# A change to a kernel

A Trainium2 kernel in raw Bass. Each change is traced through the code before it is run; then its result is given, and at the end why.

## The inputs

From the reference program:

~~~python
D_MODEL = 1024
BATCH = 1
SEQ = 512
DEPTH = 2
CHUNK = 64
N_META = 16
N_EVEN = (DEPTH + 1) // 2
N_ODD = DEPTH // 2
EPS = 1e-6
D_FF = 4 * D_MODEL
HG_HEADS = 4
HG_K = 128
HG_V = (D_MODEL // 2) // HG_HEADS
HG_KW = HG_HEADS * HG_K
HG_VW = HG_HEADS * HG_V
MLA_HEADS = 4
NOPE = 128
ROPE = 64
V_DIM = (D_MODEL // 2) // MLA_HEADS
QK_DIM = NOPE + ROPE
Q_RANK = 256
KV_RANK = 256
ROPE_THETA = 10000.0
Q_BLOCK = 128
IN_SPLITS = (HG_KW, 2 * HG_KW, 2 * HG_KW + HG_VW, 2 * HG_KW + 2 * HG_VW,
             2 * HG_KW + 2 * HG_VW + Q_RANK, 2 * HG_KW + 2 * HG_VW + Q_RANK + KV_RANK)
IN_COLS = 2 * HG_KW + 2 * HG_VW + Q_RANK + KV_RANK + ROPE
POOL_WINDOWS = (2, 4, 8, 16)
POOL_GROUPS = len(POOL_WINDOWS)
POOL_G = D_MODEL // POOL_GROUPS
DEPTH_2 = 1
N_MEM = 256
N_MIXERS = 3
MIXER_W = D_MODEL
GDN_DK = 128
GDN_DV = 128
GDN_HEADS = MIXER_W // GDN_DV
GDN_KW = GDN_HEADS * GDN_DK
GDN_VW = GDN_HEADS * GDN_DV
GDN_QKV = 2 * GDN_KW + GDN_VW
CONV_K = 4
ML_DQK = 64
def setup_inputs(seed=0):
    out = dict(first_inputs(seed))
    for name, value in second_inputs(seed + 1).items():
        if name != "x":
            out[name + "_2"] = value
    return out
def setup_inputs(seed=0):
    import zlib
    import numpy as np
    out = dict(_drawn_inputs(seed))
    spreads = {}
    factors = {'mlp_norm': 2.962,
     'hgrn_out_norm': 21.592,
     'mla_q_a_norm': 8.0,
     'mla_kv_a_norm': 8.0,
     'q_norm': 8.0,
     'k_norm': 8.0,
     'mem_norm_2': 26.268,
     'norm_pre_mix_2': 2.854,
     'norm_post_mix_2': 27.687,
     'norm_pre_ffn_2': 17.197,
     'norm_post_ffn_2': 37.112,
     'gdn_out_norm_2': 54.472,
     'pool_scale': 3.38}
    for name, (base, spread) in spreads.items():
        noise = np.random.default_rng([zlib.crc32(name.encode()), seed]).standard_normal(out[name].shape)
        drawn = base * np.exp(spread * noise) if base else spread * noise
        out[name] = __import__('jax').numpy.asarray(drawn.astype(out[name].dtype))
    for name, factor in factors.items():
        out[name] = (out[name] * factor).astype(out[name].dtype)
    return out
~~~

## The kernel

This version passes the check below. Parts that the changes do not touch are left out, as marked.

~~~python
import math
from contextlib import ExitStack
import concourse.bass as bass
import numpy as np
from concourse import mybir
F32 = mybir.dt.float32
LNEXP = "natural_log_exp_and_others"
FR = mybir.dt.float32r
U32 = mybir.dt.uint32
ALU = mybir.AluOpType
ACT = mybir.ActivationFunctionType
AXX = mybir.AxisListType.X
P = 128
D = 1024
KT = D // P
META = 16
SEQ = 512
L = META + SEQ
# ... lines 19 to 21 left out
HEADS = 4
NOPE, ROPE, RANK = 128, 64, 256
QK = NOPE + ROPE
# ... lines 25 to 27 left out
LEVELS = 7
MT = 4 * META
UNITS = HEADS * NCH
NMEM = 256
# ... lines 32 to 35 left out
SLOT = 8
NB = 4
BIG = -1.0e30
VEC = {}
_at = 0
for _n, _w in (("mix0", 8), ("mlp0", 8), ("mix1", 8), ("mlp1", 8), ("hg_out", 1), ("cq", 2), ("ckv", 2),
               ("qn", 1), ("qr", 1), ("kn", 1), ("kr", 1), ("pool", 8), ("mem", 8), ("pre_mix", 8), ("post_mix", 8),
               ("pre_ffn", 8), ("post_ffn", 8), ("gdn_out", 1), ("alog", 8), ("dtb", 8), ("conv", 24 * CONV)):
    VEC[_n] = _at
    _at += _w
NVEC = _at
FIRST = [("c%d" % x, 8) for x in range(4)] + [("kr", 4)] + [("z%d" % x, 8) for x in range(3)]
for _h in range(4):
    FIRST += [("qn%d" % _h, 2), ("qr%d" % _h, 1)]
FIRST += [("z3", 8), ("kn0", 2), ("kn1", 2), ("z4", 8), ("kn2", 2), ("kn3", 2)]
# ... lines 51 to 58 stand in the diff
    BLOCK0[_n], TILE0[_n] = _b, _t
# ... lines 60 to 69 stand in the diff
assert len(END_OF) == _t and END_OF[-1] == NBLOCKS
def last_tile(slot):
    return next(t for t, end in enumerate(END_OF) if end >= SLOT * (slot + 1))
ADDS = [7, 7, 6, 7, 6, 6, 0, 6]
SUMS = [1, 1, 1, 1, 1, 1, KT, 1]
# ... lines 75 to 78 left out
def tok(ap, n):
    if n == L:
        return ap.rearrange("p (h t) -> p h t", h=2)
    return ap[:, META:L] if n == SEQ and ap.shape[-1] == L else ap[:, 0:n]
def build(nc, xT, memT, W, vecs_d, masks_d, rope_d, gates_d, out):
    ctx = ExitStack()
    with ctx:
# ... lines 86 to 108 left out
        H = place("H", [P, KT, L], F32)
        u_at = base[0]
        scratch = u_at - NB * 2 * SLOT * P * 4 - KT * L * 4
        UH = place("UH", [P, KT, L], FR)
        UL = place("UL", [P, KT, L], FR)
        R = [place(f"R{c}", [P, L], F32) for c in range(2)]
# ... lines 115 to 117 left out
        vecs = place("vecs", [P, NVEC], F32)
        masks = place("masks", [P, LEVELS + 5, P], F32)
        zero = place("zero", [P, 1], F32)
        eps = place("eps", [P, 1], F32)
# ... lines 122 to 125 left out
        ones = masks[:, LEVELS + 2, :]
# ... lines 127 to 140 left out
        PP, PT, SR, RB = [PP0, PP1], [PT0, PT1], [SR0, SR1], [R[1], R2]
# ... lines 142 to 159 left out
        RL, SB, TD = [RL0, RL1], [SB0, SB1], [SB0, SB1]
        UX, W0, W1, DD0, DD1 = region(S0, ("UX", [P, KT, L], F32), ("W0", [P, 2, L], F32), ("W1", [P, 2, L], F32),
                                      ("DD0", [P, 2, L], F32), ("DD1", [P, 2, L], F32))
        DD = [DD0, DD1]
        END = (16512 + 212000) // 32 * 32
        KM, VMT = region(END - 8192, ("KM", [P, HEADS, NMEM], F32), ("VMT", [P, 2, 512], F32))
# ... lines 166 to 170 left out
        MEM, MSQ, MH, ML, RM, VM = region(
# ... lines 172 to 183 left out
        WU, PTD = region(scratch + 16384, ("WU", [P, 32, P], F32), ("PTD", [P, 32, P], F32))
# ... lines 185 to 187 left out
        KG = [KG0, KG1, KG2]
# ... lines 189 to 191 left out
        YG, RR, YT = [YG0, YG1], [RR0, RR1], [YT0, YT1]
# ... lines 193 to 211 left out
        GA, GS, GC = [GA0, GA1], [GS0, GS1], [GC0, GC1]
        ps = ctx.enter_context(nc.psum_tensor("ps", [P, 8, 512], F32))
# ... lines 214 to 218 left out
        tile_done = sem("tile_done")
        evac = [sem(f"evac{c}") for c in range(2)]
        consts_in, vecs_in, rope_in = sem("consts_in"), sem("vecs_in"), sem("rope_in")
        x_in = [sem(f"x_in{c}") for c in range(4)]
        zero_set = sem("zero_set")
        h_final, sq_done, sq_added = sem("h_final"), sem("sq_done"), sem("sq_added")
        sq_summed, r_ready = sem("sq_summed"), sem("r_ready")
        uh_done, u_done, r2_done = sem("uh_done"), sem("u_done"), sem("r2_done")
# ... lines 227 to 236 left out
        N = {n: sem(n) for n in ("mem_sq", "mem_sum", "mem_r", "mem_hi", "mem_lo", "mem_vt", "mem_vtc", "dd",
                                 "conv", "conv_silu", "ab", "ab_row", "ab_in", "ab_hi", "ab_lo", "ab_x", "ab_ln", "ab_g", "ab_exp",
                                 "l2_sq", "l2_sum", "l2_r", "l2_done", "ma_s", "ma_o",
                                 "ma_end", "om_hi", "om_lo", "y_t", "f_silu", "f_hh",
                                 "f_hid", "y_out")}
# ... lines 242 to 244 left out
        def psum(t, n, m=P):
            b = 2 * (t % 2)
            return ps[0:m, b:b + 2, 0:HALF] if n == L else ps[0:m, b, 0:n]
# ... lines 248 to 250 left out
        def evacuated(t):
            return evac[t % 2], t // 2 + 1 + FREE
# ... lines 253 to 255 left out
        def _(sp):
            sp.dma_start(H[:, 0:2, :], xT[:, 0:2, :]).then_inc(x_in[0], 16)
            sp.dma_start(vecs[:, :], vecs_d).then_inc(vecs_in, 16)
            sp.dma_start(raw[0][:, :, :], W[0]).then_inc(raw_in[0], 16)
            for c in range(1, 4):
                sp.dma_start(H[:, 2 * c:2 * c + 2, :], xT[:, 2 * c:2 * c + 2, :]).then_inc(x_in[c], 16)
# ... lines 262 to 275 left out
            gin, end = BLOCK0["gin"] // SLOT + NB, BLOCK0["wout2"] // SLOT + NB
# ... lines 277 to 280 left out
            sp.dma_start(spill, H[:, :, META:L]).then_inc(x_in[0], 16)
            for s in range(gin, end):
                refill(s, tile_done, TILE0["gin"] + s - gin + 1)
            sp.wait_ge(G["o"], 8)
            sp.dma_start(H[:, :, META:L], spill).then_inc(x_in[1], 16)
# ... lines 286 to 289 left out
            for k in range(KT):
                sp.wait_ge(N["y_out"], k + 1)
                sp.dma_start(out[:, k, :], H[:, k, META:L]).then_inc(out_done, 16)
            sp.wait_ge(out_done, 16 * KT)
        @block.gpsimd
        def _(pool):
            pool.memset(zero[:, :], 0.0).then_inc(zero_set, 1)
            pool.memset(eps[:, :], EPS).then_inc(zero_set, 1)
            pool.wait_ge(zero_set, 2)
            pool.wait_ge(N["ab_in"], 16)
            pool.tensor_tensor(ABH[:, :, :], ABW[:, :, :], zero[:, 0:1].rearrange("p (a b) -> p a b", a=1
                               ).to_broadcast([P, KT, 16]), ALU.add).then_inc(N["ab_hi"], 1)
            pool.wait_ge(N["ab_hi"], 1)
            pool.tensor_tensor(ABL[:, :, :], ABW[:, :, :], ABH[:, :, :].bitcast(F32), ALU.subtract
                               ).then_inc(N["ab_lo"], 1)
            for y in range(2 * HEADS):
# ... lines 306 to 311 stand in the diff
            pool.drain()
            pool.memset(XI[:, :, :].rearrange("p a b -> p (a b)")[:, 0:1024:33], 1.0).then_inc(G["clear"], 1)
            pool.wait_ge(tile_done, TILE0["wout2"])
            for p in range(2):
                for t in (T32, T64, A64, A32):
                    last = pool.memset(t[p][:, :, :], 0.0)
                last.then_inc(G["clear"], 1)
            pool.wait_ge(x_in[1], 32)
            for e in range(KT):
                pool.wait_ge(N["y_t"], e + 1)
                he = H[:, e, META:L]
                pool.tensor_tensor(he, he, GT[e % 2][:, META:L], ALU.add).then_inc(h_final, 1)
        @block.tensor
        def _(pe):
            class Stream:
                pos, tile, slots, tiles = 0, 0, 0, 0
            st = Stream()
            def take():
                s, b = st.pos // SLOT, st.pos % SLOT
                if b == 0:
                    pe.wait_ge(w_lo, s + 1 + st.slots)
                st.pos += 1
                gin = BLOCK0["gin"] <= st.pos - 1 < BLOCK0["wout2"]
# ... lines 335 to 348 left out
            def tile(ks, n, xh, xl, m=P, before=None, mid=None):
                t = st.tile
                pe.wait_ge(evac[t % 2], t // 2 + FREE + st.tiles // 2)
                dst = psum(t, n, m)
                for k in range(ks):
                    if before:
                        before(k)
                    wh, wl = take()
                    if n == L:
                        a, b = tok(xh(k), n), tok(xl(k), n)
                        for h in range(2):
                            mm = passes(dst[:, h, :], wh[:, 0:m], wl[:, 0:m], a[:, h, :], b[:, h, :], k == 0,
                                        k == ks - 1)
                    else:
                        mm = passes(dst, wh[:, 0:m], wl[:, 0:m], tok(xh(k), n), tok(xl(k), n), k == 0, k == ks - 1)
                    if mid and k == ks // 2 - 1:
                        mid()
                mm.then_inc(tile_done, 1)
                st.tile += 1
            def split_input(m):
                return lambda k: pe.wait_ge(u_done, 8 * (m - (m > 5)) + k + 1)
            def norm_sum(m):
                def ones_product(x, start, stop):
                    if m >= 3:
                        return pe.matmul(ps[:, 4, :], ones, x[:, META:L], start=start, stop=stop)
                    for h in range(2):
                        mm = pe.matmul(ps[:, 4 + h, 0:HALF], ones, x[:, h * HALF:(h + 1) * HALF], start=start, stop=stop)
                    return mm
                pe.wait_ge(sq_added, sum(ADDS[:m + 1]))
                mm = ones_product(total(m), True, ADDS[m] == KT - 1)
                if ADDS[m] < KT - 1:
                    pe.wait_ge(sq_done, KT * (m + 1))
                    mm = ones_product(SQ[1], False, True)
                mm.then_inc(sq_summed, 1)
            def norm_part(m, k):
                pe.wait_ge(sq_done, KT * m + k + 1)
                pe.matmul(ps[:, 4, :], ones, SQ[k % 2][:, META:L], start=k == 0, stop=k == KT - 1
                          ).then_inc(sq_summed, 1)
            def u(k):
# ... lines 388 to 393 stand in the diff
                        tile(KT, n, u, ul, before=split_input(m - 1) if j == 0 else None)
                    for e in range(8):
                        def hid_wait(f):
                            if e == 0:
                                pe.wait_ge(hid_done, 32 * layer + 8 * q + f + 1)
# ... lines 399 to 404 stand in the diff
            def columns(ap, c):
                return ap[:, c * P:(c + 1) * P]
            def hgrn_logs_turned(h):
                if h == 0:
                    pe.wait_ge(X["d"], 1)
# ... lines 410 to 416 left out
            def hgrn_decays(h, half):
# ... lines 418 to 426 left out
                mm.then_inc(X["D"], 1)
            def hgrn_sums(h):
# ... lines 429 to 432 left out
                mm.then_inc(X["D"], 1)
# ... lines 434 to 459 left out
            def hgrn_states(h):
# ... lines 461 to 463 left out
                mm.then_inc(X["st"], 1)
# ... lines 465 to 708 left out
            for c in (3, 4):
                pe.wait_ge(*evacuated(FT["vt%d" % c]))
# ... lines 711 to 719 left out
            for x in (14, 15):
                pe.wait_ge(*evacuated(FT["z%d" % x]))
# ... lines 722 to 727 left out
                    if e == 0 and k == HEADS:
                        pe.wait_ge(MX["dve"], 6)
                    if e == 0 and k >= HEADS:
                        pe.wait_ge(X["end"], k - HEADS + 1)
                return hook
# ... lines 733 to 752 stand in the diff
            mm.then_inc(N["mem_vt"], 1)
            mlp(4, SEQ, 1)
            pe.wait_ge(N["mem_vtc"], 1)
            pe.wait_ge(N["ab_lo"], 1)
            for k in range(KT):
                split_input(4)(k)
                mm = passes(ps[0:16, 7, :], ABH[:, k, :], ABL[:, k, :], tok(u(k), SEQ), tok(ul(k), SEQ), k == 0,
                            k == KT - 1)
            mm.then_inc(N["ab"], 1)
            norm_sum(4)
# ... lines 763 to 767 left out
            def gate_sums():
                pe.wait_ge(N["ab_g"], 1)
                pe.matmul(ps[:, 7, 128:160], upper, AB[:, 0, :], start=True, stop=True)
                pe.matmul(ps[:, 7, 160:192], ones, AB[:, 0, :], start=True, stop=True).then_inc(N["ab"], 1)
# ... lines 772 to 781 left out
            def head_norm(y, bank):
# ... lines 783 to 793 left out
                pe.matmul(ps[:, bank, :], ones, SQ[y % 2][:, META:L], start=True, stop=True).then_inc(N["l2_sum"], 1)
# ... lines 795 to 1048 left out
        def _(act):
# ... lines 1050 to 1071 left out
            def hi(m, k, vec):
                g = vecs[:, VEC[vec] + k:VEC[vec] + k + 1]
                c = META if m >= 3 else 0
                act.activation(UH[:, k, c:L], H[:, k, c:L], ACT.Copy, scale=g).then_inc(uh_done, 1)
            class Head:
                slot = 0
            def weights_hi(t, tiles=0, slots=0, to=None):
                to = to or min(END_OF[t] // SLOT + NB, NSLOTS)
                while Head.slot < to:
                    s = Head.slot
                    act.wait_ge(raw_in[s % NB], slots * (16 // NB) + 16 * (s // NB + 1))
                    if s >= NB:
                        act.wait_ge(tile_done, last_tile(s - NB) + 1 + tiles)
                    act.activation(whi[s % NB][:, :, :], raw[s % NB][:, :, :], ACT.Copy).then_inc(w_hi, 1)
                    Head.slot += 1
# ... lines 1087 to 1107 left out
            def c_rstd(x):
                r = (R2, R[1])[x]
                act.wait_ge(M["sum"], 2 * x + 2)
                act.activation(tok(r[:, :], L), ps[:, 4 + 2 * x:6 + 2 * x, 0:HALF], ACT.Ln, bias=eps[:, 0:1],
                               scale=1.0 / RANK)
# ... lines 1113 to 1181 left out
            def exps(x):
# ... lines 1183 to 1187 left out
                act.activation(PP[x % 2][0:n, 0:nk], flat[0:n, 2048:2048 + nk], ACT.Exp, bias=stat[0:n, j:j + 1],
                               scale=QK ** -0.5, accum_out=stat[0:n, 8 + j:9 + j]).then_inc(M["exp"], 1)
            def copies(x):
# ... lines 1191 to 1195 left out
                last = act.activation(PT[x % 2][0:META, 0, 0:n], flat[0:META, 3584 + P:3584 + P + n], ACT.Copy)
                if j:
                    last = act.activation(PT[x % 2][:, 1:j + 1, :].rearrange("p c v -> p (c v)"),
# ... lines 1199 to 1282 left out
            def mla_hi(h):
                act.activation(UH[:, 4 + h, :], QN[:, h, :], ACT.Copy).then_inc(M["oh"], 1)
# ... lines 1285 to 1289 left out
            act.activation(LMH[:, :], ps[0:MT, 6, 0:P], ACT.Copy).then_inc(MX["act"], 1)
# ... lines 1291 to 1294 left out
            act.activation(XM[:, :, :].rearrange("p l t -> p (l t)"), ps[:, 6, 0:5 * MT], ACT.Exp).then_inc(MX["act"], 1)
# ... lines 1296 to 1299 left out
            for h in range(HEADS):
                hgrn_exp_keys(h)
                if h == 1:
# ... lines 1303 to 1305 left out
                    act.activation(MSQR[:, :], MSQR[:, :], ACT.Exp, scale=-0.5).then_inc(MX["act"], 1)
# ... lines 1307 to 1312 left out
                else:
                    meta_done(4)
                    act.activation(KDTZ[:, :, :].rearrange("p h k -> p (h k)"), ps[0:MT, 6, :], ACT.Copy).then_inc(MX["act"], 1)
# ... lines 1316 to 1323 left out
                else:
                    meta_done(5)
                    act.activation(SM[:, :, :].rearrange("p h k -> p (h k)"), ps[:, 6, :], ACT.Copy).then_inc(MX["act"], 1)
# ... lines 1327 to 1335 left out
                if h == 0:
                    meta_done(6)
                    act.activation(MSQR[:, :], ps[:, 7, 0:MT], ACT.Square).then_inc(MX["act"], 1)
# ... lines 1339 to 1341 left out
            act.wait_ge(X["end"], HEADS)
            act.dma_start(MEM[:, :, :], memT).then_inc(x_in[3], 16)
            for e in range(KT):
                weights_hi(TILE0["wout"] + e)
            for t in (6, 7):
# ... lines 1347 to 1352 stand in the diff
                def quarter(i, last, first=False):
                    q, base = i + FQ * layer, i * 16 + b
                    for j in range(8):
                        act.wait_ge(tile_done, base + j + 1)
                        if not (first and layer == 0 and j < 2):
                            act.wait_ge(relu2_done, 8 * q + j - 1)
                        r = tok(RL[j % 2][:, :], n)
                        act.activation(r, psum(odd + j, n), ACT.Relu).then_inc(evac[(odd + j) % 2], 1)
                        act.wait_ge(evac[(odd + j) % 2], i * 8 + (b + j) // 2 + 1 + FREE)
                        act.activation(tok(HH[:, j, :], n), r, ACT.Square).then_inc(hh_done, 1)
# ... lines 1363 to 1370 stand in the diff
                            act.wait_ge(h_final, 8 * layer + e + 1)
                            if m != 2:
                                hi(m, e, {4: "pre_mix"}[m])
                            square(m, e, H[:, e, :])
                first = Head.slot
                quarter(0, False, True)
                Head.slot = first
                with act.Fori(1, FQ - 1) as i:
                    quarter(i, False)
                Head.slot = first
                quarter(FQ - 1, True)
# ... lines 1382 to 1410 stand in the diff
            act.wait_ge(N["ab_x"], 1)
            act.activation(AB[:, 3:5, :], AB[:, 1:3, :], ACT.Abs)
            act.drain()
            act.activation(AB[:, 3:5, :], AB[:, 3:5, :], ACT.Exp, scale=-1.0)
            act.drain()
            act.activation(AB[:, 5, 0:8], vecs[:, VEC["alog"]:VEC["alog"] + 8], ACT.Exp)
            act.activation(AB[:, 3:5, :], AB[:, 3:5, :], ACT.Ln, bias=1.0).then_inc(N["ab_ln"], 1)
# ... lines 1418 to 1420 left out
            def gin_hi(j):
                weights_hi(0, to=min(BLOCK0["gin"] // SLOT + j + NB, BLOCK0["wout2"] // SLOT))
            def head_square(y):
# ... lines 1424 to 1428 left out
                act.activation(SQ[y % 2][:, META:L], QKV[:, x, :], ACT.Square).then_inc(N["l2_sq"], 1)
            def head_rstd(y, bank, to):
# ... lines 1431 to 1434 left out
                act.activation(a, a, ACT.Exp, scale=-0.5).then_inc(N["l2_r"], 1)
# ... lines 1436 to 1443 left out
            def decay(j):
                act.wait_ge(G["gb"], j + 1)
                if j == 0:
                    act.wait_ge(x_in[0], 32)
                for x in range(4):
                    n = 4 * j + x
                    last = act.activation(PTD[:, n, :], ps[:, 6 + j % 2, x * P:(x + 1) * P], ACT.Exp,
                                          bias=SCAL[:, 3, n:n + 1])
                last.then_inc(G["dec"], 1)
# ... lines 1453 to 1459 left out
            act.activation(SCAL[:, 5, :], ps[:, 7, 160:192], ACT.Exp).then_inc(N["ab_exp"], 1)
# ... lines 1461 to 1511 left out
            def exps(h):
# ... lines 1513 to 1515 left out
                for c in range(4):
                    last = act.activation(am_p[h % 2][:, c, :],
                                          ps[:, 2 * (h % 2) + c // 2, NMEM * (c % 2):NMEM * (c % 2 + 1)], ACT.Exp,
                                          bias=am_s[h % 2][:, c:c + 1], scale=P ** -0.5,
# ... lines 1520 to 1524 left out
            def memory_out(h):
                act.wait_ge(N["ma_o"], h + 1)
                act.activation(ZQ[:, 8 + h, :], ps[:, 4, :], ACT.Copy).then_inc(N["ma_end"], 1)
            def keys_out(j, bank):
                c, g = j // 2, j % 2
                act.wait_ge(G["kt"], j + 1)
                for x in range(4):
                    n = 4 * j + x
                    last = act.activation(KG[c][:, 4 * g + x, :], ps[:, bank, x * P:(x + 1) * P], ACT.Copy,
                                          scale=SCAL[:, 4, n:n + 1])
# ... lines 1535 to 1537 left out
            def base(c):
# ... lines 1539 to 1544 left out
                for t, q, to in ((T32, 0, 0), (T32, 2, 32), (T64, 0, 0), (T64, 1, 32)):
                    a = 32 * q
                    last = act.activation(t[p][a:a + 32, :, to:to + 32], pairs(TDG[a:a + 32, :, :], c), ACT.Copy)
# ... lines 1548 to 1550 left out
            def memory_hi(h):
                act.activation(OMH[:, h, :], ZQ[:, 8 + h, :], ACT.Copy).then_inc(N["om_hi"], 1)
# ... lines 1553 to 1592 left out
            def queries_out(c, g):
                act.wait_ge(G["qs"], 2 * (c - 1) + g + 1)
                act.wait_ge(G["on"], 2 * (c - 1) + g + 1)
                for x in range(4):
                    n = 8 * c + 4 * g + x
                    last = act.activation(QS[g][:, x, :], ps[:, 5 + 2 * g, x * P:(x + 1) * P], ACT.Copy,
                                          scale=SCAL[:, 2, n:n + 1])
# ... lines 1600 to 1671 left out
        def _(dve):
            for first in from_one:
                dve.sem_inc(first, FREE)
            def lo(m, k, vec):
                g = vecs[:, VEC[vec] + k:VEC[vec] + k + 1]
                dve.wait_ge(uh_done, 8 * (m - (m > 5)) + k + 1)
                c = META if m >= 3 else 0
                dve.scalar_tensor_tensor(UL[:, k, c:L], H[:, k, c:L], g, UH[:, k, c:L].bitcast(F32), ALU.mult,
                                         ALU.subtract).then_inc(u_done, 1)
# ... lines 1681 to 1692 left out
            def weights_lo(t, tiles=0, slots=0, to=None):
                to = to or min(END_OF[t] // SLOT + NB - 1, NSLOTS)
                while Rest.slot < to:
                    s = Rest.slot
                    dve.wait_ge(w_hi, s + 1 + slots)
                    gin = isinstance(slots, int) and BLOCK0["gin"] <= (s + slots) * SLOT < BLOCK0["wout2"]
                    dve.tensor_tensor((rlo if gin else wlo)[s % NB][:, :, :], raw[s % NB][:, :, :], whi[s % NB][:, :, :].bitcast(F32),
                                      ALU.subtract).then_inc(w_lo, 1)
                    Rest.slot += 1
# ... lines 1702 to 1858 left out
            def hgrn_state(h):
# ... lines 1860 to 1863 left out
                for c in range(3):
                    dve.drain()
                    last = dve.scalar_tensor_tensor(S[:, c, :], S[:, c - 1, :] if c else SM[:, h, :], GL[:, c:c + 1],
# ... lines 1867 to 1893 left out
            def meta_weigh():
# ... lines 1895 to 1901 left out
                for h in range(HEADS):
                    a, b = slice(MT * h + META * h, MT * h + META * h + META), slice(META * h, META * h + META)
                    last = dve.tensor_tensor(z[:, a], XM[:, 4, b], KMC[:, b], ALU.mult)
                last.then_inc(MX["dve"], 1)
            def meta_keep():
# ... lines 1907 to 1909 left out
                for x in range(4):
                    dve.drain()
                    last = dve.copy_predicated(AMM[:, :], level[0:MT, 3 + x, 0:MT].bitcast(U32),
# ... lines 1913 to 1925 left out
            for a, x in ((LMC, LF), (VMC, ZH[:, 12:16, :]), (QMC, ZH[:, 0:4, :]), (KMC, ZH[:, 8:12, :])):
                last = dve.tensor_copy(by_head4(a[:, :]), x[:, :, 0:META])
            last.then_inc(MX["dve"], 1)
# ... lines 1929 to 1931 left out
            dve.tensor_tensor(LML[:, :], ps[0:MT, 6, 0:P], LMH[:, :].bitcast(F32), ALU.subtract).then_inc(MX["dve"], 1)
# ... lines 1933 to 1975 left out
            hgrn_lo(HEADS - 1)
            for e in range(KT):
                t = TILE0["wout"] + e
                dve.wait_ge(tile_done, t + 1)
                dve.tensor_tensor(tok(H[:, e, :], L), psum(t, L), tok(H[:, e, :], L), ALU.add).then_inc(evac[t % 2], 1)
# ... lines 1981 to 1986 stand in the diff
                    dve.wait_ge(r_ready, m)
                    dve.tensor_tensor(tok(R2[:, :], n), tok(r, n), tok(r, n), ALU.mult)
                    dve.drain()
                b = TILE0["mlp%d" % layer]
                def quarter(i, last, early=False):
                    q, base = i + FQ * layer, i * 16 + b
                    for j in range(8):
                        dve.wait_ge(evac[(b + j) % 2], i * 8 + (b + j) // 2 + 1 + FREE)
                        a, x = tok(RL[j % 2][:, :], n), tok(SB[j % 2][:, :], n)
                        dve.tensor_tensor(x, a, a, ALU.mult).then_inc(relu2_done, 1)
                        weights_lo(b + j, i * 16, i * 16)
                        dve.drain()
                        dve.wait_ge(hh_done, 8 * q + j + 1)
                        dve.tensor_tensor(tok(HL[:, j, :], n), x, tok(HH[:, j, :], n).bitcast(F32), ALU.subtract
# ... lines 2001 to 2006 stand in the diff
                        dve.wait_ge(tile_done, base + 8 + e + 1)
                        a, he = tok(TD[e % 2][:, :], n), tok(H[:, e, :], n)
                        dve.tensor_tensor(a, psum(b + e, n), tok(R2[:, :], n), ALU.mult
                                          ).then_inc(evac[(b + e) % 2], 1)
                        weights_lo(b + 8 + e, i * 16, i * 16)
                        dve.drain()
                        x = dve.tensor_tensor(he, he, a, ALU.add)
                        if last:
                            x.then_inc(h_final, 1)
                            if split and e:
                                lo(*split(e - 1))
# ... lines 2018 to 2022 left out
                with dve.Fori(1, FQ - 1) as i:
                    quarter(i, False)
                Rest.slot = first
                quarter(FQ - 1, True)
                Rest.slot = first + 16 * FQ
# ... lines 2028 to 2079 stand in the diff
            dve.wait_ge(r_ready, 5)
            dve.drain()
            dve.wait_ge(N["ab"], 1)
            dve.tensor_tensor(R2[0:16, META:L], ps[0:16, 7, :], R[0][0:16, META:L], ALU.mult).then_inc(N["ab_row"], 1)
            dve.wait_ge(N["ab"], 2)
            dve.tensor_copy(AB[:, 1:3, :].rearrange("p a (c h) -> p a c h", c=4),
# ... lines 2086 to 2089 left out
            def each_chunk(ap):
                return ap.rearrange("p (c h) -> p c h", c=1).to_broadcast([P, 4, 8])
            dve.tensor_tensor(by_chunk(AB[:, 1, :]), by_chunk(AB[:, 1, :]),
                              each_chunk(vecs[:, VEC["dtb"]:VEC["dtb"] + 8]), ALU.add).then_inc(N["ab_x"], 1)
# ... lines 2094 to 2114 left out
            for j in range(24):
                t, c = TILE0["gin"] + j, GIN_ORDER[j]
                dve.wait_ge(tile_done, t + 1)
                xp, ca = XP[j % 2], CA[j % 2]
                dve.tensor_tensor(xp[:, 3:3 + SEQ], psum(t, SEQ), R[0][:, META:L], ALU.mult).then_inc(evac[t % 2], 1)
# ... lines 2120 to 2123 left out
                for n in range(CONV - 1, -1, -1):
# ... lines 2125 to 2128 left out
                    else:
                        dve.drain()
                        last = dve.scalar_tensor_tensor(ca[:, :], xp[:, n:n + SEQ], tap, ca[:, :], ALU.mult, ALU.add)
                last.then_inc(N["conv"], 1)
                if j == 1:
# ... lines 2134 to 2138 left out
                    dve.tensor_tensor(SCAL[:, 4, :], ps[:, 7, 160:192], SCAL[:, 3, :], ALU.add).then_inc(N["ab_x"], 1)
# ... lines 2140 to 2221 left out
            def memory_lo(h):
                dve.wait_ge(N["om_hi"], h + 1)
                dve.tensor_tensor(OML[:, h, :], ZQ[:, 8 + h, :], OMH[:, h, :].bitcast(F32), ALU.subtract
                                  ).then_inc(N["om_lo"], 1)
# ... lines 2226 to 2254 left out
            def residual(c, g):
                dve.wait_ge(G["ks"], 2 * (c - 1) + g + 1)
                for x in range(4):
                    n = 8 * c + 4 * g + x
                    last = dve.scalar_tensor_tensor(RR[g][:, x, :], ps[:, 4 + 2 * g, x * P:(x + 1) * P], SCAL[:, 1, n:n + 1],
                                                    QKV[:, 16 + 4 * g + x, c * P:(c + 1) * P], ALU.mult, ALU.add)
                last.then_inc(G["r"], 1)
            def state(c, g):
                dve.wait_ge(G["kv"], 2 * c + g + 1)
                if c == 0:
                    last = dve.tensor_copy(ST8[:, 4 * g:4 * g + 4, :], by_head(4 + 2 * g))
                for x in range(4 * (c > 0)):
                    n = 8 * c + 4 * g + x
                    a = ST8[:, 4 * g + x, :]
                    last = dve.scalar_tensor_tensor(a, a, SCAL[:, 5, n:n + 1], ps[:, 4 + 2 * g, x * P:(x + 1) * P], ALU.mult,
# ... lines 2270 to 2291 left out
                dve.tensor_tensor(YL[a], YG[g][:, :, :], YH[a].bitcast(F32), ALU.subtract).then_inc(G["lo"], 1)
# ... lines 2293 to 2380 left out
            for e in range(KT):
                g = VEC["post_ffn"] + e
                x, he = GA[e % 2][:, META:L], H[:, e, META:L]
# ... lines 2384 to 2386 left out
                dve.tensor_tensor(he, he, x, ALU.add).then_inc(N["y_out"], 1)
# ... lines 2388 to 2410 left out
def pack(i):
    blocks = []
    def put(w, cols, kt=None):
        w = np.asarray(w)
        for c in cols:
            for k in range(w.shape[0] // P) if kt is None else kt:
                b = np.zeros((P, P), np.float32)
                part = w[k * P:(k + 1) * P, c:c + P]
                b[:, 0:part.shape[1]] = part
                blocks.append(b)
# ... lines 2421 to 2430 left out
    for name, _ in FIRST:
# ... lines 2432 to 2438 left out
        elif name[:2] == "qn":
            put(wq, [x * QK])
        elif name[:2] == "qr":
            halves(wq, x * QK + NOPE, ROPE)
        elif name[:2] == "kn":
            put(wkv, [2 * P * x])
        elif name == "vt4":
            for k in range(2):
                put(wkv, [2 * P * h + P for h in range(HEADS)], [k])
    put(i["w_out"][0], [P * j for j in range(8)], [4, 5, 6, 7, 0, 1, 2, 3])
    def mlp(layer):
        for q in range(FQ):
# ... lines 2451 to 2459 stand in the diff
    for j in range(8):
        put(i["w_out_2"][0], [P * j], [8, 9, 10, 11, 0, 1, 2, 3, 4, 5, 6, 7])
    for a in range(2):
        for j in range(11):
            put(i["w_ffn_in_2"][0], [P * (11 * a + j), P * (FF2 + 11 * a + j)])
        put(i["w_ffn_out_2"][0], [P * e for e in range(8)], range(11 * a, 11 * a + 11))
    assert len(blocks) == NBLOCKS, (len(blocks), NBLOCKS)
# ... lines 2467 to 2471 left out
def vectors(i):
    v = np.zeros((P, NVEC), np.float32)
    def put(name, a):
        a = np.asarray(a)
        a = a.reshape(-1, P).T
        v[:, VEC[name]:VEC[name] + a.shape[1]] = a
# ... lines 2478 to 2508 left out
~~~

## The check

Each version is built for the chip and then run in the instruction-level simulator with its race detector on. The run must end, and the outputs must be finite and agree with the reference within bounds. A version can fail by a data race, a semaphore race, a deadlock, NaN or inf, wrong values, a read of memory that it has not written, or a refusal by the build. The simulator fills memory that was never written with NaN and refuses most reads of bytes that still belong to an earlier tile.

## Change 1, to the kernel above

~~~diff
--- before.py
+++ after.py
@@ -51,8 +51,9 @@
 FIRST += [("vt%d" % x, 8 * (x == 4)) for x in range(5)] + [("z%d" % x, 8) for x in range(5, 16)]
 FT = {n: t for t, (n, _) in enumerate(FIRST)}
 STAGES = (("first", sum(k for _, k in FIRST), len(FIRST)), ("wout", 64, 8), ("mlp0", 512, 64),
-          ("memkv", 64, 8), ("pool", 16, 8), ("mlp1", 512, 64), ("gin", 288, 36), ("wout2", 96, 8),
+          ("mem", 80, 16), ("mlp1", 512, 64), ("gin", 288, 36), ("wout2", 96, 8),
           ("ffn", 528, 60))
+MEM_ORDER = ["m0", "m1", "m2", "m3", "m4", "p0", "p1", "m5", "p2", "p3", "m6", "p4", "p5", "m7", "p6", "p7"]
 BLOCK0, TILE0 = {}, {}
 _b = _t = 0
 for _n, _w, _k in STAGES:
@@ -60,10 +61,11 @@
     _b += _w
     _t += _k
 NBLOCKS = _b
+MEM_TILE = {n: TILE0["mem"] + x for x, n in enumerate(MEM_ORDER)}
 NSLOTS = _b // SLOT
 assert NSLOTS * SLOT == _b and NSLOTS % NB == 0
 def tile_ends():
-    sizes = [k for _, k in FIRST] + [8] * 8 + [8] * 64 + [8] * 8 + [2] * 8 + [8] * 64 + [8] * 36 + [12] * 8
+    sizes = [k for _, k in FIRST] + [8] * 8 + [8] * 64 + [8 if n[0] == "m" else 2 for n in MEM_ORDER] + [8] * 64 + [8] * 36 + [12] * 8
     sizes += ([8] * 22 + [11] * 8) * 2
     return np.cumsum(sizes).tolist()
 END_OF = tile_ends()
@@ -306,6 +308,16 @@
                 pool.wait_ge(M["q"], y + 1)
                 a = SQ[y % 2][0:ROPE, :]
                 pool.tensor_tensor(a, a, (SR[y % 2] if y < HEADS else KSQ)[:, :], ALU.add).then_inc(M["qa"], 1)
+            pool.wait_ge(x_in[3], 32)
+            pool.wait_ge(tile_done, TILE0["mlp0"] + 2)
+            pool.tensor_tensor(MSQ[:, :, :], MEM[:, :, :], MEM[:, :, :], ALU.mult)
+            for n in (4, 2, 1):
+                pool.drain()
+                last = pool.tensor_tensor(MSQ[:, 0:n, :], MSQ[:, 0:n, :], MSQ[:, n:2 * n, :], ALU.add)
+            last.then_inc(N["mem_sq"], 1)
+            pool.wait_ge(N["mem_r"], 1)
+            pool.tensor_tensor(MEM[:, :, :], MEM[:, :, :], RM[:, :].rearrange("p (a t) -> p a t", a=1
+                               ).to_broadcast([P, KT, NMEM]), ALU.mult).then_inc(N["mem_sq"], 1)
             pool.wait_ge(N["conv"], 24)
             pool.wait_ge(N["conv_silu"], 24 + FREE)
             pool.memset(XI[:, :, :], 0.0)
@@ -388,6 +400,9 @@
                 return UH[:, k, :]
             def ul(k):
                 return UL[:, k, :]
+            def memory_sum():
+                pe.wait_ge(N["mem_sq"], 1)
+                pe.matmul(ps[:, 6, 0:NMEM], ones, MSQ[:, 0, :], start=True, stop=True).then_inc(N["mem_sum"], 1)
             def mlp(m, n, layer):
                 def quarter(q, first=False):
                     for j in range(8):
@@ -399,6 +414,8 @@
                         tile(8, n, lambda f: HH[:, f, :], lambda f: HL[:, f, :], before=hid_wait)
                         if first and e == 0:
                             norm_sum(m - 1)
+                            if layer == 0:
+                                memory_sum()
                 quarter(0, True)
                 loop(FQ - 2, 128, 16, lambda i: quarter(i + 1))
                 quarter(FQ - 1)
@@ -733,20 +750,20 @@
             for e in range(KT):
                 tile(KT, L, lambda k: u((k + HEADS) % KT), lambda k: ul((k + HEADS) % KT), before=mixed(e))
             mlp(2, L, 0)
-            norm_sum(2)
-            pe.wait_ge(N["mem_sq"], 1)
-            for k in range(KT):
-                mm = pe.matmul(ps[:, 6, 0:NMEM], ones, MSQ[:, k, :], start=k == 0, stop=k == KT - 1)
-            mm.then_inc(N["mem_sum"], 1)
             pe.wait_ge(N["mem_lo"], KT)
-            for j in range(2 * HEADS):
-                tile(KT, NMEM, lambda k: MH[:, k, :], lambda k: ML[:, k, :])
-            for e in range(KT):
-                g = 2 * (e // 2)
-                pe.wait_ge(u_done, 16 + g + 2)
-                tile(2, SEQ, lambda k: UH[:, g + k, :], lambda k: UL[:, g + k, :])
-            pe.wait_ge(*evacuated(TILE0["memkv"] + 6))
-            pe.wait_ge(*evacuated(TILE0["memkv"] + 7))
+            for name in MEM_ORDER:
+                e = int(name[1])
+                assert st.tile == MEM_TILE[name]
+                if name[0] == "m":
+                    tile(KT, NMEM, lambda k: MH[:, k, :], lambda k: ML[:, k, :])
+                    if e == 0:
+                        norm_sum(2)
+                else:
+                    g = 2 * (e // 2)
+                    pe.wait_ge(u_done, 16 + g + 2)
+                    tile(2, SEQ, lambda k: UH[:, g + k, :], lambda k: UL[:, g + k, :])
+            pe.wait_ge(*evacuated(MEM_TILE["m6"]))
+            pe.wait_ge(*evacuated(MEM_TILE["m7"]))
             for x in range(2):
                 for h in range(HEADS):
                     mm = pe.transpose(ps[:, 6 + x, h * P:(h + 1) * P], VM[:, h, x * P:(x + 1) * P], ident)
@@ -1347,6 +1364,15 @@
                 act.wait_ge(*evacuated(TILE0["wout"] + t))
             for e in range(KT):
                 hi(1, e, "mlp0")
+            def memory_rstd():
+                act.wait_ge(N["mem_sum"], 1)
+                act.activation(RM[:, :], ps[:, 6, 0:NMEM], ACT.Ln, bias=eps[:, 0:1], scale=1.0 / D)
+                act.drain()
+                act.activation(RM[:, :], RM[:, :], ACT.Exp, scale=-0.5).then_inc(N["mem_r"], 1)
+            def memory_hi(k):
+                g = VEC["mem"] + k
+                act.wait_ge(N["mem_sq"], 2)
+                act.activation(MH[:, k, :], MEM[:, k, :], ACT.Copy, scale=vecs[:, g:g + 1]).then_inc(N["mem_hi"], 1)
             def mlp(layer, n, m):
                 odd = TILE0["mlp%d" % layer] % 2
                 b = TILE0["mlp%d" % layer]
@@ -1363,8 +1389,12 @@
                         weights_hi(b + j, i * 16, i * 16)
                         if first:
                             square(m - 1, j, H[:, j, :])
+                        if last and layer == 0:
+                            memory_hi(j)
                     if first:
                         rstd(m - 1)
+                        if layer == 0:
+                            memory_rstd()
                     for e in range(8):
                         weights_hi(b + 8 + e, i * 16, i * 16)
                         if last:
@@ -1382,29 +1412,41 @@
                 Head.slot = first + 16 * FQ
                 rstd(m)
             mlp(0, L, 2)
-            act.wait_ge(x_in[3], 32)
-            act.activation(MSQ[:, :, :], MEM[:, :, :], ACT.Square).then_inc(N["mem_sq"], 1)
-            for k in range(KT):
-                g = VEC["mem"] + k
-                act.activation(MH[:, k, :], MEM[:, k, :], ACT.Copy, scale=vecs[:, g:g + 1]).then_inc(N["mem_hi"], 1)
-            act.wait_ge(N["mem_sum"], 1)
-            act.activation(RM[:, :], ps[:, 6, 0:NMEM], ACT.Ln, bias=eps[:, 0:1], scale=1.0 / D)
-            act.drain()
-            act.activation(RM[:, :], RM[:, :], ACT.Exp, scale=-0.5).then_inc(N["mem_r"], 1)
-            for g in range(4):
+            def memory_out(x):
+                t = MEM_TILE["m%d" % x]
+                act.wait_ge(tile_done, t + 1)
+                act.activation(KM[:, x, :] if x < HEADS else VM[:, x - HEADS, :], psum(t, NMEM), ACT.Copy
+                               ).then_inc(evac[t % 2], 1)
+                weights_hi(t)
+            def pooled_hi(g):
                 act.wait_ge(N["dd"], g + 1)
                 for c in range(2):
-                    act.activation(UH[:, 2 * g + c, META:L], DD[g % 2][:, c, META:L], ACT.Copy).then_inc(uh_done, 1)
-                for t in (2 * g, 2 * g + 1):
-                    weights_hi(TILE0["memkv"] + t)
-            for e in range(KT):
-                t = TILE0["pool"] + e
-                weights_hi(t)
-                if e % 2:
-                    act.wait_ge(*evacuated(t - 1))
-                    act.wait_ge(*evacuated(t))
-                    for x in (e - 1, e):
-                        hi(3, x, "mlp1")
+                    v = VEC["mix1"] + 2 * g + c
+                    act.activation(UH[:, 2 * g + c, META:L], DD[g % 2][:, c, META:L], ACT.Copy, scale=vecs[:, v:v + 1]
+                                   ).then_inc(uh_done, 1)
+                for e in (2 * g, 2 * g + 1):
+                    weights_hi(MEM_TILE["p%d" % e])
+            def input_hi(g):
+                for e in (2 * g, 2 * g + 1):
+                    act.wait_ge(*evacuated(MEM_TILE["p%d" % e]))
+                for e in (2 * g, 2 * g + 1):
+                    hi(3, e, "mlp1")
+            memory_out(0)
+            memory_out(1)
+            memory_out(2)
+            pooled_hi(0)
+            memory_out(3)
+            memory_out(4)
+            pooled_hi(1)
+            memory_out(5)
+            pooled_hi(2)
+            memory_out(6)
+            pooled_hi(3)
+            input_hi(0)
+            input_hi(1)
+            memory_out(7)
+            input_hi(2)
+            input_hi(3)
             act.wait_ge(N["mem_vt"], 1)
             act.activation(VMT[:, :, :], ps[:, 6:8, :], ACT.Copy).then_inc(N["mem_vtc"], 1)
             mlp(1, SEQ, 4)
@@ -1981,6 +2023,11 @@
                 weights_lo(t)
             for e in range(KT):
                 lo(1, e, "mlp0")
+            def memory_lo(k):
+                g = VEC["mem"] + k
+                dve.wait_ge(N["mem_hi"], k + 1)
+                dve.scalar_tensor_tensor(ML[:, k, :], MEM[:, k, :], vecs[:, g:g + 1], MH[:, k, :].bitcast(F32), ALU.mult,
+                                         ALU.subtract).then_inc(N["mem_lo"], 1)
             def mlp(layer, n, m, split):
                 def square_rstd():
                     r = R[(m - 1) % 2][:, :]
@@ -2001,6 +2048,8 @@
                                           ).then_inc(hid_done, 1)
                         if early:
                             added(m - 1, j)
+                        if last and layer == 0:
+                            memory_lo(j)
                     if early:
                         square_rstd()
                     for e in range(8):
@@ -2028,52 +2077,61 @@
                 if split:
                     lo(*split(7))
             mlp(0, L, 2, None)
-            for k in range(KT):
-                g = VEC["mem"] + k
-                dve.wait_ge(N["mem_hi"], k + 1)
-                dve.scalar_tensor_tensor(ML[:, k, :], MEM[:, k, :], vecs[:, g:g + 1], MH[:, k, :].bitcast(F32), ALU.mult,
-                                         ALU.subtract).then_inc(N["mem_lo"], 1)
-            dve.wait_ge(r_ready, 3)
-            for k in range(KT):
-                g = VEC["mix1"] + k
-                dve.scalar_tensor_tensor(UX[:, k, :], H[:, k, :], vecs[:, g:g + 1], R[0][:, :], ALU.mult, ALU.mult)
-            dve.wait_ge(N["mem_r"], 1)
-            def pool_lo(g):
-                for c in range(2):
-                    k = 2 * g + c
-                    dve.wait_ge(uh_done, 16 + k + 1)
-                    dve.tensor_tensor(UL[:, k, META:L], DD[g % 2][:, c, META:L], UH[:, k, META:L].bitcast(F32),
-                                      ALU.subtract).then_inc(u_done, 1)
-            for g in range(4):
-                cur, a, s_ = UX[:, 2 * g:2 * g + 2, :], 0, 1
-                for x in range(g + 1):
-                    nxt = (W0, W1)[x % 2]
+            def pool_diff(g):
+                x = UX[:, 2 * g:2 * g + 2, :]
+                dve.tensor_tensor(x, H[:, 2 * g:2 * g + 2, :], R[0][:, :].rearrange("p (a t) -> p a t", a=1
+                                  ).to_broadcast([P, 2, L]), ALU.mult)
+                cur, a, s_ = x, 0, 1
+                for n in range(g + 1):
+                    nxt = (W0, W1)[n % 2]
                     a += s_
                     dve.drain()
                     dve.tensor_tensor(nxt[:, :, a:L], cur[:, :, a:L], cur[:, :, a - s_:L - s_], ALU.add)
                     cur, s_ = nxt, 2 * s_
                 dve.drain()
-                dve.scalar_tensor_tensor(DD[g % 2][:, :, META:L], cur[:, :, META:L], 1.0 / s_,
-                                         UX[:, 2 * g:2 * g + 2, META:L], ALU.mult, ALU.subtract).then_inc(N["dd"], 1)
-                for x in (2 * g, 2 * g + 1):
-                    t = TILE0["memkv"] + x
-                    d = KM[:, x, :] if x < HEADS else VM[:, x - HEADS, :]
+                dve.scalar_tensor_tensor(DD[g % 2][:, :, META:L], cur[:, :, META:L], 1.0 / s_, x[:, :, META:L],
+                                         ALU.mult, ALU.subtract).then_inc(N["dd"], 1)
+            def pool_lo(g):
+                for c in range(2):
+                    k = 2 * g + c
+                    v = VEC["mix1"] + k
+                    dve.wait_ge(uh_done, 16 + k + 1)
+                    dve.scalar_tensor_tensor(UL[:, k, META:L], DD[g % 2][:, c, META:L], vecs[:, v:v + 1],
+                                             UH[:, k, META:L].bitcast(F32), ALU.mult, ALU.subtract).then_inc(u_done, 1)
+            def pool_out(g):
+                for e in (2 * g, 2 * g + 1):
+                    t, v = MEM_TILE["p%d" % e], VEC["pool"] + e
                     dve.wait_ge(tile_done, t + 1)
-                    dve.tensor_tensor(d, psum(t, NMEM), RM[:, :], ALU.mult).then_inc(evac[t % 2], 1)
+                    he = tok(H[:, e, :], SEQ)
+                    dve.scalar_tensor_tensor(he, psum(t, SEQ), vecs[:, v:v + 1], he, ALU.mult, ALU.add
+                                             ).then_inc(evac[t % 2], 1)
                     weights_lo(t)
-                if g:
-                    pool_lo(g - 1)
+            def input_lo(g):
+                for e in (2 * g, 2 * g + 1):
+                    lo(3, e, "mlp1")
+            weights_lo(MEM_TILE["m0"])
+            dve.wait_ge(r_ready, 3)
+            pool_diff(0)
+            weights_lo(MEM_TILE["m2"])
+            pool_lo(0)
+            pool_diff(1)
+            weights_lo(MEM_TILE["m4"])
+            pool_lo(1)
+            pool_out(0)
+            pool_diff(2)
+            weights_lo(MEM_TILE["m5"])
+            pool_lo(2)
+            pool_out(1)
+            pool_diff(3)
+            weights_lo(MEM_TILE["m6"])
             pool_lo(3)
-            for e in range(KT):
-                t, g = TILE0["pool"] + e, VEC["pool"] + e
-                dve.wait_ge(tile_done, t + 1)
-                he = tok(H[:, e, :], SEQ)
-                dve.scalar_tensor_tensor(he, psum(t, SEQ), vecs[:, g:g + 1], he, ALU.mult, ALU.add
-                                         ).then_inc(evac[t % 2], 1)
-                weights_lo(t)
-                if e % 2:
-                    for x in (e - 1, e):
-                        lo(3, x, "mlp1")
+            input_lo(0)
+            pool_out(2)
+            input_lo(1)
+            weights_lo(MEM_TILE["m7"])
+            input_lo(2)
+            pool_out(3)
+            input_lo(3)
             mlp(1, SEQ, 4, lambda e: (4, e, "pre_mix"))
             for x in range(2):
                 dve.memset(XP[x][:, 0:CONV - 1], 0.0)
@@ -2451,9 +2509,12 @@
             put(i["w_mlp_up"][layer], [P * (8 * q + j) for j in range(8)])
             put(i["w_mlp_down"][layer], [P * e for e in range(8)], range(8 * q, 8 * q + 8))
     mlp(0)
-    put(i["w_mem_kv_2"][0], [P * j for j in range(8)])
-    for g in range(4):
-        put(i["pool_w"][0][g], [0, P])
+    for name in MEM_ORDER:
+        x = int(name[1])
+        if name[0] == "m":
+            put(i["w_mem_kv_2"][0], [P * x])
+        else:
+            put(i["pool_w"][0][x // 2], [P * (x % 2)])
     mlp(1)
     gin = i["gdn_w_in_2"][0]
     put(gin, [P * j for j in GIN_ORDER + list(range(24, 32))] + [4112 + P * j for j in range(4)])
~~~

### Trace

1. The hunks in order.
 - Stages: `memkv` (64 blocks, 8 tiles) and `pool` (16, 8) become `mem` (80, 16). `MEM_ORDER` interleaves m0..m7 with p0..p7; `MEM_TILE` and the sizes in `tile_ends()` follow.
 - GpSimd: squares MEM into MSQ, folds it, incs `mem_sq`; later scales MEM by RM and incs `mem_sq` again.
 - PE `memory_sum`: one ones-product into bank 6, called in mlp 0's first quarter.
 - PE mem stage: 16 tiles in `MEM_ORDER`, `norm_sum(2)` after m0, waits on m6 and m7 before the VM transposes.
 - ACT: `memory_rstd` and `memory_hi` inside mlp 0; then `memory_out`, `pooled_hi`, `input_hi` in a fixed list. ACT now evacuates the m tiles.
 - DVE: `memory_lo` in the last quarter; then `pool_diff`, `pool_lo`, `pool_out`, `input_lo` and `weights_lo` in a fixed list.
 - `pack`: blocks put in `MEM_ORDER`.

2. Counts. FIRST holds 32 (c) + 4 (kr) + 24 (z0–2) + 12 (q) + 8 + 4 + 8 + 4 + 8 (vt4) + 88 (z5–15) = 192 blocks. With wout 64 and mlp0 512, mem starts at block 768, slot 96, on a slot boundary. Ends inside the stage are m0 8, m1 16, m2 24, m3 32, m4 40, p0 42, p1 44, m5 52, p2 54, p3 56, m6 64, p4 66, p5 68, m7 76, p6 78, p7 80. `pack` puts 8 blocks per m (1024 rows) and 2 per p, in the same order, which agrees.

3. GpSimd square. The chain of folds has `pool.drain()` before each, and `last.then_inc(N["mem_sq"], 1)` precedes PE's `pe.wait_ge(N["mem_sq"], 1)`. The scaling waits `mem_r`, and `memory_hi` waits `mem_sq` 2. Both operands are SBUF, so GpSimd may take them. The region layout of MSQ and MEM is left out, so whether `TILE0["mlp0"] + 2` frees those bytes is not decidable here.

4. RM path. `memory_sum` writes bank 6 after the first e tile; `memory_rstd` reads it after `mem_sum`. Mlp tiles use banks 0–3 through `psum`, and `norm_sum` for m below 3 uses 4 and 5. ACT reaches `memory_rstd` before its e loop. Does PE need ACT's e-loop weights to finish tile e = 0? Eight j tiles of weights have been converted ahead, and `NB` slots of lead cover e = 0, so `mem_sum` arrives.

5. Entry to the stage. At `weights_hi(wout 7)` Head is 256/8 + 4 = 36; mlp 0 spans 64 slots, so it leaves Head at 100, and DVE's Rest at 99. Slots 96, 97, 98 are split, so m0, m1, m2 have their weights. ACT's `rstd(m)` for m = 2 needs `norm_sum(2)`, which PE issues after m0; m0 needs `mem_lo` 8, given in DVE's last quarter. No cycle lies there.

6. First trips of the lists. ACT `memory_out(0..2)` converts slots 100, 101, 102, each waiting on the tile it has just read. DVE `weights_lo(m0)` splits 99, `pool_diff(0)` gives dd 1, `weights_lo(m2)` splits 100 and 101. ACT `pooled_hi(0)` writes UH 0 and 1, then `weights_hi(p0)`: `to` = 810//8 + 4 = 105, so slots 103 and 104, waiting on m3 and m4. Can m4 finish while ACT is there? `tile` waits for the evacuation of the tile two back; m2 is evacuated, slot 100 is split by DVE, so m4 finishes. That part goes forward.

7. Second trip. ACT `memory_out(3)` and `memory_out(4)` evacuate m3 and m4 and convert nothing new. DVE runs `pool_lo(0)`, `pool_diff(1)` (dd 2) and `weights_lo(m4)` (slots 102, 103). PE runs p0 and p1 with `u_done` 18. ACT `pooled_hi(1)` writes UH 2 and 3, then `weights_hi(p2)`: 822//8 + 4 = 106, slot 105, `last_tile(101)` = first end at or above 816 = m5. DVE `pool_lo(1)` and `pool_out(0)` evacuate p0 and p1, so m5 (two after p0) can run: its blocks lie in slots 101 and 102, both split. That wait is met.

8. Now `weights_hi(p3)` in the same `pooled_hi(1)`: `to` = 824//8 + 4 = 107, so slot 106 is converted, after `act.wait_ge(tile_done, last_tile(s - NB) + 1 + tiles)` with s - NB = 102. `last_tile(102)` is the first tile whose end is at least 824, which is p3 itself. Can PE finish p3 while ACT stands on that wait? In the order p3 has index 9 and m5 index 7, the same parity. `pe.wait_ge(evac[t % 2], t // 2 + FREE + st.tiles // 2)` requires m5 evacuated before p3 begins.

9. Who evacuates m5? Only `memory_out(5)` increments that evac, on ACT; DVE's `pool_out` handles p tiles alone. ACT's list reads `pooled_hi(1)` then `memory_out(5)`. So ACT waits for p3 done, p3 waits for m5's evac, and that evac is behind ACT's own wait. ScalarE's stream runs its waits in program order, so `memory_out(5)` cannot overtake.

10. Does another increment lift PE's wait? p2 is the other parity, m6 is later than p3, and FREE is on both sides of the count. Could Head already be at 107? The largest earlier `to` is 106, from p2. So the cycle stands on every schedule. DVE then stops in `pool_lo(2)`, whose `uh_done` comes from `pooled_hi(2)`.

11. Remaining places. `pooled_hi(0)` had the same shape but reached only m4, whose predecessor m2 was already read. The later calls have the same form and are never reached. The folded `mix1` scale in `pooled_hi` and `pool_lo` matches the removed UX scaling, since a per-channel factor passes through the window sums.

12. Weighing. The hidden region overlaps remain merely possible faults; the p3, m5, `memory_out(5)` cycle is certain and needs only printed lines. The forecast is a deadlock in the mem stage, with ACT at slot 106 and PE at the start of p3.

Verdict before the run: it deadlocks (chance of passing: 3 in 100).

### Result

The version deadlocked.

~~~text
DeadlockException: Deadlock detected!
simulate(): machine quiescent with 27 timeline(s) still parked — deadlock:
  core 0 I-12048: parked on SemWait { wait: SyncWait { sync_type: semaphore, id: 106, ant_name: Some("tile_done"), wait_mode: sem_ge_imm, wait_value: Some(120), wait_reg: None }, receive_overhead_ns: 8 }
  core 0 I-14795: parked on SemWait { wait: SyncWait { sync_type: semaphore, id: 122, ant_name: Some("uh_done"), wait_mode: sem_ge_imm, wait_value: Some(21), wait_reg: None }, receive_overhead_ns: 7 }
[cut]
~~~

## Trying a fix

Steps 8 and 9 found it. `tile_done` 120 is ScalarE's wait for p3, tile 119, before slot 106; `uh_done` 21 is `pool_lo(2)`, waiting for `pooled_hi(2)`. The cut message omits PE. `pooled_hi(3)` repeats the slip: slot 108 needs m7, and p4's evacuation lies behind `input_hi(0)`.

~~~diff
--- before.py
+++ after.py
@@ -1425,6 +1425,4 @@
                     act.activation(UH[:, 2 * g + c, META:L], DD[g % 2][:, c, META:L], ACT.Copy, scale=vecs[:, v:v + 1]
                                    ).then_inc(uh_done, 1)
-                for e in (2 * g, 2 * g + 1):
-                    weights_hi(MEM_TILE["p%d" % e])
             def input_hi(g):
                 for e in (2 * g, 2 * g + 1):
@@ -1448,4 +1446,5 @@
             input_hi(2)
             input_hi(3)
+            weights_hi(MEM_TILE["p7"])
             act.wait_ge(N["mem_vt"], 1)
             act.activation(VMT[:, :, :], ps[:, 6:8, :], ACT.Copy).then_inc(N["mem_vtc"], 1)
~~~

`memory_out(3)` to `memory_out(7)` now convert slots 103 to 108, each after evacuating its own tile; m6's call takes slot 106 after p3. The final call converts slot 109, so Head enters mlp 1 at 110 and Rest at 109, as the loop needs. Walking all three lists leaves no cycle on printed lines. The remaining risk is a race or overlap in the left-out MEM, MSQ and RM regions or refills, which the deadlock could have hidden. Chance of passing: 80 in 100.

The patched version passed the check.

The pass confirms that the patch cures the deadlock: each refill now follows the evacuations that its tile needs, and the interleaved order stays. It places two refills later than the tile that frees their slot requires: slot 106 waits behind `memory_out(6)` although p3 frees it, and slot 109 follows `input_hi(3)` although p7 frees it. No run tested the `pooled_hi(3)` cycle alone, and the patched version was not run on a chip.

## Why change 1 failed

The rule comes from the code's counting waits and in-order issue: an engine must not wait for a tile whose start needs an evacuation that stands later in that engine's own stream, or that stands in another engine's stream behind a wait which only the first engine's later instructions can meet. In the passing kernel DVE evacuated the memkv and pool tiles, and no evacuation that an ACT weight wait needed stood behind that same wait. A chip would hang too (not run): the Trainium skill names unsatisfiable semaphore waits as a cause of hangs.

The trace in hindsight. The forecast was right. Steps 8 and 9 decided it, and both hold. The recounts agree: mem starts at block 768, p2's `to` is 106 and p3's is 107. Step 10's stop in `pool_lo(2)` agrees with the run.

Step 11 left the later calls at having the same form. Walked one by one, they differ: `pooled_hi(2)` can finish once m5 is evacuated, while `pooled_hi(3)` closes a cycle of its own through m7 and p4.

Step 3 left the MSQ and MEM layout open, since those lines are not printed; the deadlock does not settle it. The patched version passed with the GpSimd lines unchanged, so the checker raised no objection there; the chip stays untested.

To carry over. When an evacuation moves onto the engine that also refills weight slots, compute for each refill the last tile it waits on, and check that every evacuation this tile needs, from that engine or from one that waits on it, can happen before the refill.
